# A change to a kernel

A Trainium2 kernel in raw Bass. Each change is traced through the code before it is run; then its result is given, and at the end why.

## The inputs

From the reference program:

~~~python
D_MODEL = 1024
BATCH = 1
SEQ = 256
DEPTH = 2
HEAD_DIM = 64
CONV_CH = D_MODEL // 4
FOX_HEADS = (D_MODEL // 4) // HEAD_DIM
DIL_HEADS = (D_MODEL // 2) // HEAD_DIM
FOX_W = FOX_HEADS * HEAD_DIM
DIL_W = DIL_HEADS * HEAD_DIM
CONV_K = 31
DIL_CONFIGS = ((128, 1), (512, 4), (2048, 16))
BLK = 128
ROPE_THETA = 10000.0
D_FF = 2816
ALPHA = (2 * DEPTH) ** 0.25
BETA = (8 * DEPTH) ** -0.25
LN_EPS = 1e-5
FORGET_BIAS_CENTER = 3.0
IN_WIDTHS = (CONV_CH, CONV_CH, FOX_W, FOX_W, FOX_W, FOX_HEADS, DIL_W, DIL_W, DIL_W)
IN_COLS = sum(IN_WIDTHS)
SPLIT_POINTS = tuple(int(v) for v in np.cumsum(IN_WIDTHS)[:-1])
kernel_name = "hymba_style_conv_fox_dilated_deepnorm"
_drawn_inputs = setup_inputs
def setup_inputs(seed: int = 0) -> dict:
    key = jax.random.key(seed)
    ks = jax.random.split(key, 12)
    f32 = jnp.float32
    x = jax.random.normal(ks[0], (BATCH, SEQ, D_MODEL), f32)
    w_in = jax.random.normal(ks[1], (DEPTH, D_MODEL, IN_COLS), f32) * D_MODEL ** -0.5
    w_o = jax.random.normal(ks[2], (DEPTH, D_MODEL, D_MODEL), f32) * (D_MODEL ** -0.5) * BETA
    forget_bias = FORGET_BIAS_CENTER + 0.5 * jax.random.normal(ks[3], (DEPTH, FOX_HEADS), f32)
    conv_w = jax.random.normal(ks[4], (DEPTH, CONV_K, CONV_CH), f32) * CONV_K ** -0.5
    conv_b = 0.02 * jax.random.normal(ks[5], (DEPTH, CONV_CH), f32)
    conv_ln_g = 1.0 + 0.02 * jax.random.normal(ks[6], (DEPTH, CONV_CH), f32)
    conv_ln_b = 0.02 * jax.random.normal(ks[7], (DEPTH, CONV_CH), f32)
    ffn_w_in = jax.random.normal(ks[8], (DEPTH, 2, D_MODEL, 2 * D_FF), f32) * D_MODEL ** -0.5
    ffn_w_out = jax.random.normal(ks[9], (DEPTH, 2, D_FF, D_MODEL), f32) * (D_FF ** -0.5) * BETA
    ln_g = 1.0 + 0.02 * jax.random.normal(ks[10], (DEPTH, 3, D_MODEL), f32)
    ln_b = 0.02 * jax.random.normal(ks[11], (DEPTH, 3, D_MODEL), f32)
    return {"x": x, "w_in": w_in, "w_o": w_o, "forget_bias": forget_bias,
            "conv_w": conv_w, "conv_b": conv_b, "conv_ln_g": conv_ln_g,
            "conv_ln_b": conv_ln_b, "ffn_w_in": ffn_w_in, "ffn_w_out": ffn_w_out,
            "ln_g": ln_g, "ln_b": ln_b}
def setup_inputs(seed=0):
    import zlib
    import numpy as np
    out = dict(_drawn_inputs(seed))
    spreads = {}
    factors = {'conv_b': 8.0, 'conv_ln_g': 22.221, 'conv_ln_b': 22.446, 'forget_bias': 26.488}
    for name, (base, spread) in spreads.items():
        noise = np.random.default_rng([zlib.crc32(name.encode()), seed]).standard_normal(out[name].shape)
        drawn = base * np.exp(spread * noise) if base else spread * noise
        out[name] = __import__('jax').numpy.asarray(drawn.astype(out[name].dtype))
    for name, factor in factors.items():
        out[name] = (out[name] * factor).astype(out[name].dtype)
    return out
~~~

## The kernel

This version passes the check below. Parts that the changes do not touch are left out, as marked.

~~~python
from contextlib import ExitStack
import numpy as np
import concourse.bass as bass
from concourse import mybir
F32 = mybir.dt.float32
F32R = mybir.dt.float32r
ALU = mybir.AluOpType
ACT = mybir.ActivationFunctionType
AX = mybir.AxisListType
P = 128
SEQ, D, DEPTH = 256, 1024, 2
T = SEQ // P
KT = D // P
BANK = 512
HALVES = D // BANK
HD = 64
CONV_CH, FOX_H, DIL_H, CONV_K = 256, 4, 8, 31
CB = CONV_CH // P
D_FF = 2816
CHUNK = 256
NCH = D_FF // CHUNK
ALPHA = (2 * DEPTH) ** 0.25
SCALE = (0.5, 1.0, 0.5)
EPS = 1e-5
MASKED = -(2.0 ** 100)
COL_CONV, COL_FQK, COL_FV = 0, 512, 1024
COL_CQ = COL_FV + FOX_H * HD + FOX_H
COL_CK, COL_CV = COL_CQ + DIL_H * HD, COL_CQ + 2 * DIL_H * HD
FVF = FOX_H * HD + FOX_H
FFN_UNITS = 3 * NCH
MIX_UNITS = 15
BASE = {0: 0, 1: FFN_UNITS, 2: FFN_UNITS + MIX_UNITS}
UNITS = 2 * FFN_UNITS + MIX_UNITS
RING = 3
# ... lines 35 to 71 stand in the diff
    inv = (1.0 / (np.float32(10000.0) ** (np.arange(0, HD, 2, dtype=np.float32) / np.float32(HD)))).astype(np.float32)
    ang = (pos[:, None] * inv[None, :]).astype(np.float32)
# ... lines 74 to 76 left out
    q, k = np.arange(SEQ)[:, None], np.arange(SEQ)[None, :]
    causal = k <= q
    count = (causal & (q - k <= 128)).astype(int) + (causal & ((q - k) % 4 == 0)) + (causal & ((q - k) % 16 == 0))
# ... lines 80 to 84 left out
    after = tri((q > k).astype(np.float32))
# ... lines 86 to 88 left out
def trunk(nc, x, w_in, w_o, ffn_in, ffn_out, ln_gb, conv_wb, rows, consts, out):
    with ExitStack() as ctx:
        def sb(name, shape, dt=F32):
            return ctx.enter_context(nc.sbuf_tensor(name, shape, dt))
        def sem(name):
            return ctx.enter_context(nc.semaphore(name))
        raw = sb("raw", [P, RING, SLOT])
# ... lines 96 to 100 left out
        yT_hi = sb("yT_hi", [P, KT, SEQ], F32R)
# ... lines 102 to 118 left out
        conv_u = sb("conv_u", [P, T, CONV_CH])
# ... lines 120 to 128 left out
        cv = sb("cv", [P, T, DIL_H * HD])
        fqT = sb("fqT", [P, FOX_H // 2, SEQ])
        fkT = sb("fkT", [P, FOX_H // 2, SEQ])
        fv = sb("fv", [P, T, FOX_H * HD])
        fz = sb("fz", [P, T, FOX_H])
        fe = sb("fe", [P, T, FOX_H])
        fl = sb("fl", [P, T, FOX_H])
        lf = sb("lf", [P, T, FOX_H])
        lg = sb("lg", [P, FOX_H, CAUSAL])
        prob = sb("prob", [P, 4, CAUSAL])
# ... lines 139 to 141 left out
        rden = sb("rden", [P, 2, T])
        bank = [ctx.enter_context(nc.psum_tensor(f"bank{i}", [P, BANK], F32)) for i in range(4)]
        ybank = [ctx.enter_context(nc.psum_tensor(f"ybank{i}", [P, BANK], F32)) for i in range(4)]
        at, view = 0, []
        for width in (P, P, P, CAUSAL, 2 * CAUSAL, T * 32, T * 64):
            view.append(cst[:, at:at + width])
            at += width
        ident, ones, tri_le, tri_after, masks, cos_t, sin_t = view
# ... lines 150 to 153 left out
        fbias = small[:, 2 * CONV_CH:2 * CONV_CH + FOX_H]
        per = {}
        def counted(name, n):
            s = sem(name)
            per[name] = n
            return s
# ... lines 160 to 162 left out
        unit_used = counted("unit_used", UNITS)
# ... lines 164 to 170 left out
        hT_psum = counted("hT_psum", 2)
        hT_hi_done = counted("hT_hi_done", 2 * NCH)
# ... lines 173 to 179 stand in the diff
        var_ready = counted("var_ready", 3 * T + T)
        rstd_ready = counted("rstd_ready", 3 * T + T)
# ... lines 182 to 187 left out
        proj_done = counted("proj_done", 6 * T)
        egate_ready = counted("egate_ready", T)
        u_ready = counted("u_ready", T)
        rope_mul = counted("rope_mul", 2 * T)
        rope_ready = counted("rope_ready", 2 * T)
        cv_ready = counted("cv_ready", T)
        fv_ready = counted("fv_ready", T)
        fz_ready = counted("fz_ready", T)
        lf_ready = counted("lf_ready", 1)
        fe_ready = counted("fe_ready", 1)
        fl_ready = counted("fl_ready", 2)
        lg_ready = counted("lg_ready", 1)
        uT_psum = counted("uT_psum", 1)
# ... lines 201 to 206 left out
        cln_ready = counted("cln_ready", T)
# ... lines 208 to 210 left out
        yaT_ready = counted("yaT_ready", 1)
        s_done = counted("s_done", HEADS)
# ... lines 213 to 220 stand in the diff
        y_hi_done = counted("y_hi_done", HEADS // 2)
        y_ready = counted("y_ready", HEADS // 2)
# ... lines 223 to 232 left out
        def count(s, l, k):
            return l * per[s.name] + k
# ... lines 235 to 240 left out
        def _(eng):
# ... lines 242 to 251 left out
            def load_ffn_in(l, w, u_static, u, half, c):
                wait_slot(l, u)
                s = u_static % RING
                for g in range(2):
                    dst = raw[:, s, 0:UNIT].rearrange("p (k g n) -> p k g n", k=4, g=2)[:, :, g, :]
                    src = ffn_in_v[bass.ds(2 * l + w, 1), g, :, 4 * half:4 * half + 4, bass.ds(c * CHUNK, CHUNK)]
                    eng.dma_start(dst, src.rearrange("a p k n -> (a p) k n")).then_inc(raw_loaded[s], 16)
            def load_ffn_out(l, w, u_static, u, c):
                wait_slot(l, u)
                s = u_static % RING
                for j in range(2):
                    dst = raw[:, s, 0:UNIT].rearrange("p (k n) -> p k n", k=2)[:, j, :]
                    src = ffn_out_v[bass.ds(2 * l + w, 1), :, bass.ds(2 * c + j, 1), :]
                    eng.dma_start(dst, src.rearrange("a p k n -> (a p) (k n)")).then_inc(raw_loaded[s], 16)
# ... lines 266 to 280 left out
            def load_unit(l, u, view, source):
                wait_slot(l, BASE[1] + u)
                k = source.shape[1] // 2
                for j in range(2):
                    eng.dma_start(view[:, j * k:j * k + k, :], source[:, j * k:j * k + k, :])\
                       .then_inc(raw_loaded[u % RING], 16)
            def mixer(l):
# ... lines 288 to 299 stand in the diff
                        eng.dma_start(small[:, :], rows[bass.ds(l, 1), 0, :].broadcast_to([P, rows.shape[2]]))\
                           .then_inc(small_loaded, 16)
                        eng.dma_start(cwb[:, :, :].rearrange("p c k -> p (c k)"),
                                      conv_wb[bass.ds(l, 1)].rearrange("a p n -> (a p) n")).then_inc(small_loaded, 16)
                for u, (k0, _) in WO_KT.items():
                    view = raw[:, u % RING, 0:UNIT].rearrange("p (k n) -> p k n", k=2)
# ... lines 306 to 310 left out
            def load_pieces(u):
                src = ffn_in[0, 0].rearrange("(k p) (g n) -> p k g n", p=P, g=2)
                for k in range(4):
                    dst = raw[:, u, k * BANK:(k + 1) * BANK].rearrange("p (g n) -> p g n", g=2)
                    eng.dma_start(dst, src[:, 4 * u + k, :, 0:CHUNK]).then_inc(piece_loaded[4 * u + k], 16)
# ... lines 316 to 328 left out
        def _(eng):
            def wait_unit(l, u):
                eng.wait_ge(lo_done, unit_count(l, u) + RING)
            def frees(first, signal):
                if signal is not None:
                    first.then_inc(signal, 1)
            def transposes(dst, blocks, last_unit=None):
                for n, blk in enumerate(blocks):
                    m = eng.transpose(dst[:, n * P:(n + 1) * P], blk, ident)
                    if n == 0:
                        frees(m, last_unit)
                return m
# ... lines 341 to 353 left out
            def project(dst, slot, half, t, width=BANK, kts=4, last_unit=None, parts=("hi", "lo"),
                        ks=None, onto=False):
                wh = w_hi[:, slot, 0:kts * width].rearrange("p (k n) -> p k n", k=kts)
                wl = w_lo[:, slot, 0:kts * width].rearrange("p (k n) -> p k n", k=kts)
                tok = slice(t * P, (t + 1) * P)
                for k in ks or range(kts):
                    kk = kts * half + k
                    if "hi" in parts:
                        m = eng.matmul(dst, xT_hi[:, kk, tok], wh[:, k, :], start=kk == 0 and not onto, stop=False,
                                       skip_group_check=onto)
                        if k == 0:
                            frees(m, last_unit)
                        m = eng.matmul(dst, xT_hi[:, kk, tok], wl[:, k, :], start=False, stop=False,
                                       skip_group_check=onto)
                    if "lo" in parts:
                        m = eng.matmul(dst, xT_lo[:, kk, tok], wh[:, k, :], start=False, stop=kk == KT - 1,
                                       skip_group_check=onto)
                return m
# ... lines 372 to 455 left out
            def ffn(l, w):
# ... lines 457 to 471 left out
                def gate_up(c, last_unit=None):
# ... lines 473 to 475 left out
                    if last_unit is not None:
                        gate_up_T(s[2], 0, 0, last_unit)
                        gate_up_T(s[2], 0, 1).then_inc(unit_used, 1)
                        hidden_T(l, w)
                    else:
                        gate_up_wide(s[2], 0, 0)
                        gate_up_wide(s[2], 0, 1).then_inc(unit_used, 1)
# ... lines 483 to 488 left out
                def chunk(c, last_unit=None):
# ... lines 490 to 493 left out
                    out_product(s[1], hT[0], 1).then_inc(unit_used, 1)
# ... lines 495 to 503 left out
                out_product(s[1], hT[0], 1, halves=(1,)).then_inc(unit_used, 1)
                out_product(s[2], hT[1], 1, ends=y_done)
# ... lines 506 to 516 stand in the diff
                        .then_inc(convT_psum, 1)
                    return
                fox = p >= DIL_H // 2
                n = p - fox * DIL_H // 2
                qs, ks = (fqT, fkT) if fox else (qT, kT)
# ... lines 522 to 531 left out
                for i in range(2 if fox else 0):
                    h = 2 * n + i
                    eng.wait_ge(lg_ready, count(lg_ready, l, 1))
                    eng.matmul(bank[i][:, 0:P], tri_le, lg[:, h, 0:P], start=False, stop=False, skip_group_check=True)
                    eng.matmul(bank[i][:, P:2 * P], ones, lg[:, h, 0:P], start=False, stop=False,
                               skip_group_check=True)
# ... lines 538 to 566 stand in the diff
                        m = eng.matmul(bank[3][i * HD:(i + 1) * HD, toks], v[:, t, (n + i) * HD:(n + i + 1) * HD],
                                       probT[:, i, cols], start=t == 0, stop=t == 1)
                m.then_inc(pv_done, 1)
            def project_T(slot, half, m, last_unit=None):
                wh = w_hi[:, slot, 0:UNIT].rearrange("p (k n) -> p k n", k=4)
                wl = w_lo[:, slot, 0:UNIT].rearrange("p (k n) -> p k n", k=4)
                dst, cols = ybank[m // 2][:, (m % 2) * SEQ:(m % 2 + 1) * SEQ], slice(m * P, (m + 1) * P)
                for k in range(4):
                    kk = 4 * half + k
                    e = eng.matmul(dst, wh[:, k, cols], xT_hi[:, kk, :], start=kk == 0 and m % 2 == 0, stop=False,
                                   skip_group_check=True)
                    if k == 0:
                        frees(e, last_unit)
                    eng.matmul(dst, wh[:, k, cols], xT_lo[:, kk, :], start=False, stop=False, skip_group_check=True)
                    e = eng.matmul(dst, wl[:, k, cols], xT_hi[:, kk, :], start=False, stop=kk == KT - 1,
                                   skip_group_check=True)
                return e
            def fill(l, u, t, half):
                s, part = u % RING, (u, t, half)
# ... lines 586 to 611 stand in the diff
                    yT = yT_hi[:, k0:k0 + 2, :], yT_lo[:, k0:k0 + 2, :]
                    m = out_product(s, yT, t, ends=y_done if u == 14 else None, halves=(half,),
                                    last_unit=unit_used if u == 11 and first else None)
                    if u < 14 and last:
                        m.then_inc(unit_used, 1)
            def rotated_T(l, which, last_unit):
                for n in which:
                    eng.wait_ge(rope_ready, count(rope_ready, l, n + 1))
                    if n == 1:
                        eng.wait_ge(uT_ready, count(uT_ready, l, 1))
                    if n >= 2:
                        eng.wait_ge(qkT_ready, count(qkT_ready, l, n - 1))
                    transposes(bank[3 - n % T], [qk[:, n % T, p * P:(p + 1) * P] for p in range(4)],
                               last_unit if n % T == 0 else None).then_inc(qk_psum, 1)
            def mixer(l):
                b = BASE[1]
                for t in range(T):
# ... lines 629 to 632 left out
                    if t == T - 1:
                        m.then_inc(unit_used, 1)
                    else:
# ... lines 636 to 668 stand in the diff
                        if lagged and i in (1, 2):
# ... lines 670 to 675 stand in the diff
            open_sums()
            eng.wait_ge(cst_loaded, 16)
# ... lines 678 to 680 left out
                ffn(l, 1)
        @block.scalar
# ... lines 683 to 689 stand in the diff
            def pieces_hi(u):
                for k in range(4):
                    cols = slice(k * BANK, (k + 1) * BANK)
                    eng.wait_ge(piece_loaded[4 * u + k], 16)
                    eng.activation(w_hi[:, u, cols], raw[:, u, cols], ACT.Copy)\
                       .then_inc(piece_hi if k < 3 else hi_done, 1)
            def stage_hi(l, j, tiles):
                for t in tiles:
                    for h in range(HALVES):
                        eng.wait_ge(xT_psum, count(xT_psum, l, 4 * j + 2 * t + h + 1))
                        eng.activation(xT_hi[:, 4 * h:4 * h + 4, t * P:(t + 1) * P],
                                       bank[2 + h][:, :].rearrange("p (k n) -> p k n", k=4), ACT.Copy)\
                           .then_inc(xT_hi_done, 1)
            def begin_sum(l, j, t):
# ... lines 704 to 711 stand in the diff
                    eng.wait_ge(xn_ready, count(xn_ready, l, 4 * j + 2 * t + h + 1))
                    eng.activation(ybank[2 * t + h][:, :], xn[:, t, h * BANK:(h + 1) * BANK], ACT.Copy,
                                   scale=ALPHA / SCALE[j]).then_inc(sum_begun, 1)
# ... lines 715 to 717 left out
            def halves_out(l, w, f, c, j):
                eng.wait_ge(gu_done, count(gu_done, l, f * T + j + 1 + c * T))
                eng.wait_ge(h_ready, count(h_ready, l, f * T + c * T))
                eng.activation(gate[:, j, :], bank[2 * j][:, 0:SEQ], ACT.Copy).then_inc(gate_copied, 1)
                eng.wait_ge(hT_ready, count(hT_ready, l, f + c))
                eng.activation(hid[:, j, :], bank[2 * j + 1][:, 0:SEQ], ACT.Copy).then_inc(up_copied, 1)
# ... lines 724 to 730 left out
            def hidden_hi(l, b, f, c, buf=0):
                eng.wait_ge(h_ready, count(h_ready, l, (f + 1) * T + c * T))
                if buf == 0:
                    eng.wait_ge(unit_used, unit_count(l, b + 3 * c + 1 + RING))
                eng.activation(hT[buf][0], hid[:, :, :], ACT.Copy).then_inc(hT_hi_done, 1)
            def ffn(l, w):
                b, f = BASE[2 * w], w * NCH
                first, last = l == w == 0, l == DEPTH - 1 and w == 1
# ... lines 739 to 776 left out
            def mixer(l):
                b = BASE[1]
                stage_hi(l, 1, (0,))
                split_hi(l, b, 2)
                stage_hi(l, 1, (1,))
                for t in range(T):
                    eng.wait_ge(proj_done, count(proj_done, l, t + 1))
# ... lines 784 to 807 stand in the diff
                def exponent(p, i):
                    h = 2 * p + i
                    eng.wait_ge(mx_ready, count(mx_ready, l, h + 1))
                    for t, cols in enumerate((slice(0, P), slice(P, CAUSAL))):
# ... lines 812 to 829 stand in the diff
                        if kind == "pair":
                            exponent(p, i)
                        if s == FQ_STEP:
# ... lines 833 to 848 stand in the diff
                    if s == CONV_SLOT + 1:
# ... lines 850 to 861 stand in the diff
            eng.dma_start(cst[:, 0:EARLY], consts[:, 0:EARLY]).then_inc(cst_loaded, 16)
# ... lines 863 to 868 left out
        @block.vector
# ... lines 870 to 876 stand in the diff
            def pieces_lo(u):
                for k in range(4):
                    cols = slice(k * BANK, (k + 1) * BANK)
# ... lines 880 to 894 left out
            def layer_norm(l, j, next_unit):
                def step(t, k):
                    return count(ln_step, l, 5 * (T * j + t) + k)
                for t in range(T):
                    for h in range(HALVES):
                        eng.wait_ge(y_done, count(y_done, l, HALVES * (T * j + t) + h + 1))
                        eng.bn_stats(stats[:, t, h, :], ybank[2 * t + h][:, :]).then_inc(ln_step, 1)
                    wait_apart(ln_step, step(t, 2), t)
                    eng.bn_aggr(mv[:, t, :], stats[:, t, :, :].rearrange("p a b -> p (a b)")).then_inc(ln_step, 1)
                    eng.wait_ge(ln_step, step(t, 3))
# ... lines 905 to 975 left out
            def gated_conv_input(l, t):
                eng.wait_ge(egate_ready, count(egate_ready, l, t + 1))
                eng.tensor_tensor(conv_u[:, t, :], bank[t][:, 0:CONV_CH], egate[:, t, :], ALU.mult)\
                   .then_inc(u_ready, 1)
            def rope(l, n):
                t, src = n % T, ybank[n]
                eng.wait_ge(proj_done, count(proj_done, l, T + n + 1))
                if n > 0:
                    eng.wait_ge(rope_ready, count(rope_ready, l, n))
                eng.tensor_tensor(rope_c[:, :].rearrange("p (g e) -> p g e", e=32),
                                  src[:, :].rearrange("p (g e) -> p g e", e=32),
                                  cos_t[:, t:t + 1, :].broadcast_to([P, 2 * DIL_H, 32]), ALU.mult)
                halves = dict(h=DIL_H, s=2)
                swapped = src[:, :].rearrange("p (h s e) -> p h s e", **halves)[:, :, ::-1, :]
                sin4 = sin_t[:, t, :].rearrange("p (h s e) -> p h s e", h=1, s=2).broadcast_to([P, DIL_H, 2, 32])
                eng.tensor_tensor(rope_s[:, :].rearrange("p (h s e) -> p h s e", **halves), swapped, sin4, ALU.mult)\
                   .then_inc(rope_mul, 1)
                if n >= T:
# ... lines 994 to 1001 stand in the diff
                        src, w = uT[:, cb, k:k + SEQ], cwb[:, cb, k:k + 1]
                        if k == 0:
                            eng.tensor_scalar(acc[:, cb, :], src, w, cwb[:, cb, CONV_K:CONV_K + 1], ALU.mult, ALU.add)\
                               .then_inc(conv_step, 1)
                        else:
                            eng.wait_ge(conv_step, count(conv_step, l, CB * (k - 1) + cb + 1))
                            eng.scalar_tensor_tensor(acc[:, cb, :], src, w, acc[:, cb, :], ALU.mult, ALU.add)\
                               .then_inc(conv_step, 1)
            def conv_norm_first(l):
                src = bank[0]
                eng.wait_ge(convT_psum, count(convT_psum, l, 1))
                for t in range(T):
                    eng.bn_stats(stats[:, t, 0, :], src[:, t * CONV_CH:(t + 1) * CONV_CH]).then_inc(cln_step, 1)
# ... lines 1015 to 1017 left out
                for t in range(T):
                    eng.wait_ge(cln_step, count(cln_step, l, T + t + 1))
                    eng.tensor_scalar(vareps[:, t:t + 1], mv[:, t, 1:2], EPS, None, ALU.add).then_inc(var_ready, 1)
                    eng.scalar_tensor_tensor(ya[:, t, :], src[:, t * CONV_CH:(t + 1) * CONV_CH], mv[:, t, 0:1], conv_g,
                                             ALU.subtract, ALU.mult).then_inc(cln_step, 1)
                for t in range(T):
                    eng.wait_ge(rstd_ready, count(rstd_ready, l, RSTD_CONV + t + 1))
# ... lines 1025 to 1039 stand in the diff
                    at = slice(CAUSAL * (h >= DIL_H) + cols.start, CAUSAL * (h >= DIL_H) + cols.stop)
                    e = eng.tensor_tensor_reduce(masked[:, h % 2, cols], bank[h % 2][:, cols], masks[:, at], 1.0,
                                                 3.0e38, ALU.add, ALU.min, negmax[:, h % 2, t:t + 1])
                e.then_inc(mx_ready, 1)
# ... lines 1044 to 1056 stand in the diff
                    eng.wait_ge(y_hi_done, count(y_hi_done, l, pair + 1))
                    eng.tensor_tensor(yT_lo[:, Y_KT[pair], :], bank[3][:, 0:SEQ], yT_hi[:, Y_KT[pair], :].bitcast(F32),
                                      ALU.subtract).then_inc(y_ready, 1)
            def mixer(l):
                b = BASE[1]
                eng.wait_ge(setup_done, 1)
                split_lo(l, b, 2)
# ... lines 1064 to 1117 stand in the diff
            eng.memset(uT[:, :, 0:CONV_K - 1], 0.0)
            for l in range(DEPTH):
# ... lines 1120 to 1165 left out
~~~

## The check

Each version is built for the chip and then run in the instruction-level simulator with its race detector on. The run must end, and the outputs must be finite and agree with the reference within bounds. A version can fail by a data race, a semaphore race, a deadlock, NaN or inf, wrong values, a read of memory that it has not written, or a refusal by the build. The simulator fills memory that was never written with NaN and refuses most reads of bytes that still belong to an earlier tile. The race detector takes semaphore waits and drains, with what follows from them, as order. Queue order serves between TensorE's matmuls and transposes, except in the row-tile case below; on another engine it does not order a compute instruction's write after an earlier compute instruction's read, whatever the distance. It also counts as data races, when nothing orders them, two engines on one PSUM bank and 32-partition quadrant, reads included; two matmuls from different row tiles of one tiling mode into one bank and quadrant; and two Pool instructions in which different Q7 cores both read or both write the same 16 partitions, the cores being counted from each operand's start partition. A wait on an engine's compute instruction covers its earlier compute instructions. Most reads of SBUF or PSUM bytes last written under another tensor's name are refused, padding included.

## Change 1, to the kernel above

~~~diff
--- before.py
+++ after.py
@@ -35,37 +35,37 @@
 UNIT = 4 * BANK
 SLOT = KT * FVF
 assert UNITS % RING == 0 and all(b % RING == 0 for b in BASE.values()) and SLOT >= UNIT
-SLOTS = [("pair", 0), ("pair", 1), ("pair", 2), ("pair", 3), ("pair", 4), ("conv", 0), ("pair", 5)]
+SLOTS = [("pair", 0), ("pair", 1), ("pair", 2), ("pair", 3), ("pair", 4), ("pair", 5), ("conv", 0)]
 CONV_SLOT = SLOTS.index(("conv", 0))
 STEPS = len(SLOTS) + 1
 HEADS = DIL_H + FOX_H
 PAIRS = HEADS // 2
-FILL = {0: ([(8, 0, 0), (8, 0, 1), (8, 1, 0), (8, 1, 1)], [], [], []),
-        1: ([(9, 0, 0)], [(9, 0, 1)], [(9, 1, 0)], []),
-        2: ([(9, 1, 1)], [(10, 0, 0)], [(10, 0, 1)], []),
-        3: ([(10, 1, 0)], [(10, 1, 1)], [(11, 1, 0)], []),
-        4: ([(11, 1, 1)], [(11, 0, 0)], [(11, 0, 1)], []),
+FILL = {0: ([(9, 0, 0), (9, 0, 1), (9, 1, 0)], [], [], []),
+        1: ([(9, 1, 1)], [], [(10, 0, 0)], []),
+        2: ([(10, 0, 1)], [(10, 1, 0)], [(10, 1, 1)], []),
+        3: ([], [(11, 1, 0)], [(11, 1, 1)], []),
+        4: ([(11, 0, 0)], [(11, 0, 1)], [], []),
         5: ([(12, 0, 0)], [(12, 0, 1)], [(12, 1, 0)], []),
-        6: ([(12, 1, 1)], [(13, 0, 0)], [(13, 0, 1)], []),
-        7: ([], [(13, 1, 0)], [], [(13, 1, 1), (14, 0, 0), (14, 0, 1), (14, 1, 0), (14, 1, 1)])}
+        6: ([], [], [], [(12, 1, 1)]),
+        7: ([(13, 0, 0), (13, 0, 1)], [(13, 1, 0), (13, 1, 1), (14, 0, 0), (14, 0, 1), (14, 1, 0), (14, 1, 1)], [], [])}
 ORDER = [part for step in range(STEPS) for group in FILL[step] for part in group]
-FIRST = {u: next(p for p in ORDER if p[0] == u) for u in range(8, 15)}
-LAST = {u: [p for p in ORDER if p[0] == u][-1] for u in range(8, 15)}
-HI_AT = {0: 10, 1: 11, 3: 12, 4: 13, 5: 14, 6: 15}
-FV_STEP, FL_STEP, LG_STEP, FQ_STEP = 1, 2, 3, 3
-BEGIN_AT = {2: 1, 4: 0}
-WO_KT = {11: (4, 5), 12: (6, 7), 13: (0, 1), 14: (2, 3)}
+FIRST = {u: next(p for p in ORDER if p[0] == u) for u in range(9, 15)}
+LAST = {u: [p for p in ORDER if p[0] == u][-1] for u in range(9, 15)}
+HI_AT = {0: 11, 2: 12, 4: 13, 5: 14, 6: 15}
+FQ_STEP = 3
+BEGIN_AT = {1: 1, 3: 0}
+WO_KT = {11: (4, 5), 12: (6, 7), 13: (2, 3), 14: (0, 1)}
 Y_KT = (4, 5, 6, 7, 2, 3)
 RSTD_AT, RSTD_CONV = (0, 4, 6), 2
 EARLY = P
 CAUSAL = 3 * P
 TAPS_AT = {}
 _tap = 1
-for _where, _n in [(("unit", 5), 5), (("unit", 6), 6), (("unit", 7), 7)] + \
-        [(("step", s), n) for s, n in enumerate((4, 1, 1, 2, 4))]:
+for _where, _n in [(("unit", 4), 3), (("unit", 6), 3), (("unit", 8), 5), (("unit", 9), 3)] + \
+        [(("step", s), n) for s, n in enumerate((3, 1, 4, 1, 4, 3))]:
     TAPS_AT[_where] = range(_tap, _tap + _n)
     _tap += _n
-assert len(ORDER) == 28 and len(TAPS_AT) == 8
+assert len(ORDER) == 24
 assert sum(len(r) for r in TAPS_AT.values()) == CONV_K - 1
 def consts_array():
     pos = np.arange(SEQ, dtype=np.float32)
@@ -173,7 +173,6 @@
         hT_ready = counted("hT_ready", 2 * NCH)
         sum_open = sem("sum_open")
         zeros_ready = sem("zeros_ready")
-        fv_zeroed = counted("fv_zeroed", T)
         sum_begun = counted("sum_begun", 3 * T * HALVES)
         y_done = counted("y_done", 3 * T * HALVES)
         ln_step = counted("ln_step", 3 * T * 5)
@@ -213,8 +212,7 @@
         mx_ready = counted("mx_ready", HEADS)
         exp_done = counted("exp_done", HEADS)
         rden_done = counted("rden_done", HEADS)
-        p_even = counted("p_even", PAIRS)
-        p_odd = counted("p_odd", PAIRS)
+        p_ready = counted("p_ready", HEADS)
         pT_psum = counted("pT_psum", HEADS)
         pT_ready = counted("pT_ready", HEADS)
         pv_done = counted("pv_done", PAIRS)
@@ -288,12 +286,12 @@
                 w_l = w_in_v[bass.ds(l, 1)].rearrange("a p k n -> (a p) k n")
                 o_l = w_o_v[bass.ds(l, 1)].rearrange("a p k n -> (a p) k n")
                 for g, col in enumerate((COL_CONV, COL_CQ, COL_CK, COL_CV, COL_FQK)):
-                    if col == COL_FQK:
+                    if col == COL_CV:
                         load_gb(l, 1)
-                        view = raw[:, 8 % RING, :].rearrange("p (k n) -> p k n", k=KT)
-                        load_unit(l, 8, view, w_l[:, :, COL_FV:COL_FV + FVF])
+                        view = raw[:, 6 % RING, :].rearrange("p (k n) -> p k n", k=KT)
+                        load_unit(l, 6, view, w_l[:, :, COL_FV:COL_FV + FVF])
                     for half in range(2):
-                        u = 2 * g + half + (col == COL_FQK)
+                        u = 2 * g + half + (g >= 3)
                         view = raw[:, u % RING, 0:UNIT].rearrange("p (k n) -> p k n", k=4)
                         load_unit(l, u, view, w_l[:, 4 * half:4 * half + 4, col:col + BANK])
                     if g == 0:
@@ -506,11 +504,10 @@
             def scores(l, s):
                 kind, p = SLOTS[s]
                 if s == 0:
-                    eng.wait_ge(cv_ready, count(cv_ready, l, T))
+                    eng.wait_ge(fv_ready, count(fv_ready, l, T))
+                    eng.wait_ge(fz_ready, count(fz_ready, l, T))
                 elif SLOTS[s - 1][0] == "pair":
                     eng.wait_ge(mx_ready, count(mx_ready, l, 2 * SLOTS[s - 1][1] + 2))
-                else:
-                    eng.wait_ge(cln_ready, count(cln_ready, l, T))
                 if kind == "conv":
                     eng.wait_ge(conv_step, count(conv_step, l, CB * CONV_K))
                     transposes(bank[0], [acc[:, cb, t * P:(t + 1) * P] for t in range(T) for cb in range(CB)])\
@@ -538,29 +535,24 @@
                     eng.matmul(bank[i][:, P:CAUSAL], tri_le, lg[:, h, P:CAUSAL], start=False, stop=True,
                                skip_group_check=True).then_inc(s_done, 1)
             def conv_y_T(l):
-                eng.wait_ge(pT_ready, count(pT_ready, l, 2 * PAIRS - 2))
+                eng.wait_ge(pT_ready, count(pT_ready, l, 2 * PAIRS))
                 eng.wait_ge(ya_ready, count(ya_ready, l, 1))
                 transposes(bank[2], [yb[:, t, cb * P:(cb + 1) * P] for cb in range(CB) for t in range(T)])\
                     .then_inc(yaT_psum, 1)
             def probs_T(l, p, i):
                 h = 2 * p + i
-                if i == 0:
-                    eng.wait_ge(p_even, count(p_even, l, p + 1))
-                else:
-                    eng.wait_ge(p_odd, count(p_odd, l, p + 1))
+                eng.wait_ge(p_ready, count(p_ready, l, h + 1))
                 if h > 0:
                     eng.wait_ge(pT_ready, count(pT_ready, l, h))
-                if p == PAIRS - 1:
-                    eng.wait_ge(yaT_ready, count(yaT_ready, l, 1))
                 transposes(bank[2], [prob[:, h % 4, j * P:(j + 1) * P] for j in range(3)]).then_inc(pT_psum, 1)
             def values(l, p):
                 eng.wait_ge(pT_ready, count(pT_ready, l, 2 * p + 2))
                 if p > 0:
                     eng.wait_ge(y_ready, count(y_ready, l, p))
                 if p >= DIL_H // 2:
-                    eng.wait_ge(fv_ready, count(fv_ready, l, T))
                     v, n = fv, 2 * p - DIL_H
                 else:
+                    eng.wait_ge(cv_ready, count(cv_ready, l, T))
                     v, n = cv, 2 * p
                 for t, (cols, toks) in enumerate(((slice(0, SEQ), slice(0, SEQ)), (slice(SEQ, CAUSAL), slice(P, SEQ)))):
                     for i in range(2):
@@ -586,26 +578,18 @@
                 first, last = part == FIRST[u], part == LAST[u]
                 if first:
                     wait_unit(l, BASE[1] + u)
-                if u == 8:
-                    if first:
-                        eng.wait_ge(fv_zeroed, count(fv_zeroed, l, T))
-                    m = project(ybank[2 + t][:, 0:FVF], s, 0, t, FVF, KT, ks=range(4 * half, 4 * half + 4), onto=True)
-                    if half == 1:
-                        m.then_inc(proj_done, 1)
-                elif u in (9, 10):
-                    if u == 9 and first:
-                        eng.wait_ge(rope_mul, count(rope_mul, l, T))
-                    m = project_T(s, u - 9, 2 * t + half, unit_used if u == 9 and first else None)
+                if u in (9, 10):
+                    m = project_T(s, u - 9, 2 * t + half)
                     if u == 10 and half == 1:
                         m.then_inc(proj_done, 1)
                     elif last:
                         m.then_inc(unit_used, 1)
                 else:
                     if first:
-                        if u == 13:
+                        if u == 14:
                             eng.wait_ge(yaT_ready, count(yaT_ready, l, 1))
                         else:
-                            eng.wait_ge(y_ready, count(y_ready, l, {11: 2, 12: 4, 14: 6}[u]))
+                            eng.wait_ge(y_ready, count(y_ready, l, {11: 2, 12: 4, 13: 6}[u]))
                     if u == 11 and half == 0:
                         eng.wait_ge(sum_begun, count(sum_begun, l, 4 + (2 if t == T - 1 else 4)))
                     k0 = WO_KT[u][0]
@@ -636,33 +620,34 @@
                         wait_unit(l, b + 1)
                     eng.wait_ge(xT_ready, count(xT_ready, l, 4 + 2 * t + 2))
                     project(bank[t][:, :], 1, 1, t).then_inc(proj_done, 1)
-                for g, dst in enumerate((ybank[0:2], ybank[2:4], bank[0:2]), 1):
-                    if g == 3:
-                        eng.wait_ge(u_ready, count(u_ready, l, T))
+                def halves(u, dst, last_unit=None, between=None):
                     for half in range(2):
-                        u = 2 * g + half
-                        wait_unit(l, b + u)
+                        wait_unit(l, b + u + half)
                         for t in range(T):
-                            m = project(dst[t][:, :], u % RING, half, t,
-                                        last_unit=unit_used if g == 1 and half == t == 0 else None)
+                            m = project(dst[t][:, :], (u + half) % RING, half, t,
+                                        last_unit=last_unit if half == t == 0 else None)
                             if half == 1:
                                 m.then_inc(proj_done, 1)
                         if half == 0:
                             m.then_inc(unit_used, 1)
-                        if g == 3 and half == 0:
-                            rotated_T(l, range(2, 4), None)
-                    if g == 1:
-                        eng.wait_ge(u_ready, count(u_ready, l, T))
-                        transposes(bank[2], [conv_u[:, t, cb * P:(cb + 1) * P] for cb in range(CB) for t in range(T)],
-                                   unit_used).then_inc(uT_psum, 1)
-                    elif g == 2:
-                        rotated_T(l, range(2), unit_used)
+                            if between is not None:
+                                between()
+                def conv_input_T():
+                    eng.wait_ge(u_ready, count(u_ready, l, T))
+                    transposes(bank[2], [conv_u[:, t, cb * P:(cb + 1) * P] for cb in range(CB) for t in range(T)])\
+                        .then_inc(uT_psum, 1)
+                halves(2, ybank[0:2], unit_used, conv_input_T)
+                halves(4, ybank[2:4], unit_used)
+                rotated_T(l, range(2), unit_used)
+                wait_unit(l, b + 6)
+                for t in range(T):
+                    project(bank[t][:, 0:FVF], 6 % RING, 0, t, FVF, KT).then_inc(proj_done, 1)
+                eng.wait_ge(rope_mul, count(rope_mul, l, 2 * T))
+                halves(7, ybank[2:4], unit_used, lambda: rotated_T(l, range(2, 4), None))
                 eng.wait_ge(setup_done, 1)
                 for s in range(STEPS):
                     if s < len(SLOTS):
                         scores(l, s)
-                    if s == CONV_SLOT + 1:
-                        conv_y_T(l)
                     groups = FILL[s]
                     lagged = s > 0 and SLOTS[s - 1][0] == "pair"
                     for i in range(4):
@@ -670,6 +655,8 @@
                             probs_T(l, SLOTS[s - 1][1], i - 1)
                         if lagged and i == 3:
                             values(l, SLOTS[s - 1][1])
+                        if s == CONV_SLOT + 1 and i == 1:
+                            conv_y_T(l)
                         for part in groups[i]:
                             fill(l, *part)
             eng.sem_inc(unit_used, RING - 1)
@@ -683,7 +670,7 @@
         def _(eng):
             def split_hi(l, b, u, c=0):
                 s = (b + u) % RING
-                width = SLOT if b == BASE[1] and u == 8 and isinstance(c, int) else UNIT
+                width = SLOT if b == BASE[1] and u == 6 and isinstance(c, int) else UNIT
                 eng.wait_ge(raw_loaded[s], slot_load(l, b + u, c))
                 eng.wait_ge(unit_used, unit_count(l, b + u + 3 * c))
                 eng.activation(w_hi[:, s, 0:width], raw[:, s, 0:width], ACT.Copy).then_inc(hi_done, 1)
@@ -704,8 +691,7 @@
                 if j == 1 and t == 0:
                     eng.wait_ge(qkT_ready, count(qkT_ready, l, 2 * T + 2))
                 elif j == 1:
-                    eng.wait_ge(fv_ready, count(fv_ready, l, T))
-                    eng.wait_ge(fz_ready, count(fz_ready, l, T))
+                    eng.wait_ge(cv_ready, count(cv_ready, l, T))
                 elif l == j == 0:
                     eng.wait_ge(sum_open, 1)
                 for h in range(HALVES):
@@ -784,24 +770,40 @@
                     eng.activation(egate[:, t, :], bank[t][:, CONV_CH:2 * CONV_CH], ACT.Sigmoid)\
                        .then_inc(egate_ready, 1)
                     split_hi(l, b, 3 + t)
-                split_hi(l, b, 5)
                 eng.wait_ge(uT_psum, count(uT_psum, l, 1))
                 eng.activation(uT[:, :, CONV_K - 1:], bank[2][:, :].rearrange("p (c n) -> p c n", c=CB), ACT.Copy)\
                    .then_inc(uT_ready, 1)
+                split_hi(l, b, 5)
                 split_hi(l, b, 6)
                 split_hi(l, b, 7)
-                for n in range(2 * T):
+                def rotated_out(n):
                     t = n % T
-                    if n == T:
-                        split_hi(l, b, 8)
                     eng.wait_ge(qk_psum, count(qk_psum, l, n + 1))
                     dst = (qT, kT)[n // T]
                     eng.activation(dst[:, :, t * P:(t + 1) * P], bank[3 - t][:, :].rearrange("p (k n) -> p k n", k=4),
                                    ACT.Copy, scale=-HD ** -0.5 if n < T else 1.0).then_inc(qkT_ready, 1)
+                rotated_out(0)
+                rotated_out(1)
+                split_hi(l, b, 8)
+                for t in range(T):
+                    eng.wait_ge(proj_done, count(proj_done, l, 3 * T + t + 1))
+                    eng.activation(fv[:, t, :], bank[t][:, 0:FOX_H * HD], ACT.Copy).then_inc(fv_ready, 1)
                 split_hi(l, b, 9)
-                for t in range(T):
-                    eng.wait_ge(proj_done, count(proj_done, l, 3 * T + t + 1))
-                    eng.activation(cv[:, t, :], bank[t][:, :], ACT.Copy).then_inc(cv_ready, 1)
+                eng.wait_ge(fe_ready, count(fe_ready, l, 1))
+                eng.activation(fl[:, :, :], fe[:, :, :], ACT.Exp).then_inc(fl_ready, 1)
+                eng.wait_ge(fl_ready, count(fl_ready, l, 1))
+                eng.activation(fl[:, :, :], fl[:, :, :], ACT.Ln, bias=1.0).then_inc(fl_ready, 1)
+                rotated_out(2)
+                rotated_out(3)
+                split_hi(l, b, 10)
+                eng.wait_ge(lf_ready, count(lf_ready, l, 1))
+                for h in range(FOX_H):
+                    for t, cols in enumerate((slice(0, P), slice(P, CAUSAL))):
+                        e = eng.activation(lg[:, h, cols], tri_after[:, cols], ACT.Copy, scale=lf[:, t, h:h + 1])
+                e.then_inc(lg_ready, 1)
+                for t in range(T):
+                    eng.wait_ge(proj_done, count(proj_done, l, 4 * T + t + 1))
+                    eng.activation(cv[:, t, :], ybank[2 + t][:, :], ACT.Copy).then_inc(cv_ready, 1)
                 def probs_out(p, i):
                     eng.wait_ge(pT_psum, count(pT_psum, l, 2 * p + i + 1))
                     eng.activation(probT[:, i, :], bank[2][:, 0:CAUSAL], ACT.Copy).then_inc(pT_ready, 1)
@@ -812,18 +814,9 @@
                         e = eng.activation(prob[:, h % 4, cols], masked[:, i, cols], ACT.Exp, scale=-1.0,
                                            bias=negmax[:, i, t:t + 1], accum_out=den[:, i, t:t + 1])
                     e.then_inc(exp_done, 1)
-                def normalise_even(p):
-                    h = 2 * p
-                    eng.wait_ge(rden_done, count(rden_done, l, h + 1))
-                    for t, cols in enumerate((slice(0, P), slice(P, CAUSAL))):
-                        e = eng.activation(prob[:, h % 4, cols], prob[:, h % 4, cols], ACT.Copy,
-                                           scale=rden[:, 0, t:t + 1])
-                    e.then_inc(p_even, 1)
                 for s in range(STEPS):
                     kind, p = SLOTS[s] if s < len(SLOTS) else ("none", 0)
                     lagged = s > 0 and SLOTS[s - 1][0] == "pair"
-                    if s in BEGIN_AT and BEGIN_AT[s] == 0:
-                        begin_sum(l, 1, 0)
                     for i in range(2):
                         if lagged:
                             probs_out(SLOTS[s - 1][1], i)
@@ -833,16 +826,12 @@
                             eng.wait_ge(proj_done, count(proj_done, l, 5 * T + i + 1))
                             eng.activation((fqT, fkT)[i][:, :, :], ybank[i][:, :].rearrange("p (k n) -> p k n", k=2),
                                            ACT.Copy, scale=(-HD ** -0.5, 1.0)[i]).then_inc(qkT_ready, 1)
-                        if s == FV_STEP:
-                            eng.wait_ge(proj_done, count(proj_done, l, 4 * T + i + 1))
-                            eng.activation(fv[:, i, :], ybank[2 + i][:, 0:FOX_H * HD], ACT.Copy).then_inc(fv_ready, 1)
-                    if s == FL_STEP:
-                        eng.wait_ge(fe_ready, count(fe_ready, l, 1))
-                        eng.activation(fl[:, :, :], fe[:, :, :], ACT.Exp).then_inc(fl_ready, 1)
-                        eng.wait_ge(fl_ready, count(fl_ready, l, 1))
-                        eng.activation(fl[:, :, :], fl[:, :, :], ACT.Ln, bias=1.0).then_inc(fl_ready, 1)
-                    if kind == "pair":
-                        normalise_even(p)
+                    if s in BEGIN_AT:
+                        begin_sum(l, 1, BEGIN_AT[s])
+                    if lagged:
+                        pair = SLOTS[s - 1][1]
+                        eng.wait_ge(pv_done, count(pv_done, l, pair + 1))
+                        eng.activation(yT_hi[:, Y_KT[pair], :], bank[3][:, 0:SEQ], ACT.Copy).then_inc(y_hi_done, 1)
                     if s == CONV_SLOT:
                         eng.wait_ge(cln_ready, count(cln_ready, l, T))
                         eng.activation(yb[:, :, :], ya[:, :, :], ACT.Silu).then_inc(ya_ready, 1)
@@ -850,12 +839,6 @@
                         eng.wait_ge(yaT_psum, count(yaT_psum, l, 1))
                         eng.activation(yT_hi[:, 0:CB, :], bank[2][:, :].rearrange("p (k n) -> p k n", k=CB), ACT.Copy)\
                            .then_inc(yaT_hi_done, 1)
-                    if s in BEGIN_AT and BEGIN_AT[s] == 1:
-                        begin_sum(l, 1, 1)
-                    if lagged:
-                        pair = SLOTS[s - 1][1]
-                        eng.wait_ge(pv_done, count(pv_done, l, pair + 1))
-                        eng.activation(yT_hi[:, Y_KT[pair], :], bank[3][:, 0:SEQ], ACT.Copy).then_inc(y_hi_done, 1)
                     if s in HI_AT:
                         split_hi(l, b, HI_AT[s])
                 split_hi(l, b, 16)
@@ -870,7 +853,7 @@
         def _(eng):
             def split_lo(l, b, u, c=0):
                 s = (b + u) % RING
-                width = SLOT if b == BASE[1] and u == 8 and isinstance(c, int) else UNIT
+                width = SLOT if b == BASE[1] and u == 6 and isinstance(c, int) else UNIT
                 eng.wait_ge(hi_done, count(hi_done, l, b + u + 1 + 3 * c))
                 eng.tensor_tensor(w_lo[:, s, 0:width], raw[:, s, 0:width], w_hi[:, s, 0:width].bitcast(F32),
                                   ALU.subtract).then_inc(lo_done, 1)
@@ -994,8 +977,6 @@
                     eng.wait_ge(qk_psum, count(qk_psum, l, n - T + 1))
                 eng.wait_ge(rope_mul, count(rope_mul, l, n + 1))
                 eng.tensor_tensor(qk[:, n % T, :], rope_c[:, :], rope_s[:, :], ALU.add).then_inc(rope_ready, 1)
-                if n >= T:
-                    eng.memset(src[:, 0:FVF], 0.0).then_inc(fv_zeroed, 1)
             def taps(l, which):
                 for k in which:
                     for cb in range(CB):
@@ -1025,15 +1006,17 @@
                     eng.wait_ge(cln_step, count(cln_step, l, 2 * T + t + 1))
                     eng.scalar_tensor_tensor(ya[:, t, :], ya[:, t, :], rstd[:, t:t + 1], conv_b, ALU.mult, ALU.add)\
                        .then_inc(cln_ready, 1)
+            def gate_sums(l):
+                for t in range(T):
+                    eng.wait_ge(proj_done, count(proj_done, l, 3 * T + t + 1))
+                    eng.tensor_tensor(fz[:, t, :], bank[t][:, FOX_H * HD:FVF], fbias, ALU.add).then_inc(fz_ready, 1)
+                eng.wait_ge(fz_ready, count(fz_ready, l, T))
+                eng.scalar_tensor_tensor(fe[:, :, :], fz[:, :, :], -1.0, fz[:, :, :], ALU.mult, ALU.min)\
+                   .then_inc(fe_ready, 1)
             def log_gates(l):
                 eng.wait_ge(fl_ready, count(fl_ready, l, 2))
                 eng.scalar_tensor_tensor(lf[:, :, :], fz[:, :, :], 0.0, fl[:, :, :], ALU.min, ALU.subtract)\
                    .then_inc(lf_ready, 1)
-                eng.wait_ge(lf_ready, count(lf_ready, l, 1))
-                for h in range(FOX_H):
-                    for t, cols in enumerate((slice(0, P), slice(P, CAUSAL))):
-                        e = eng.tensor_scalar(lg[:, h, cols], tri_after[:, cols], lf[:, t, h:h + 1], None, ALU.mult)
-                e.then_inc(lg_ready, 1)
             def mask_and_max(l, h):
                 eng.wait_ge(s_done, count(s_done, l, h + 1))
                 for t, cols in enumerate((slice(0, P), slice(P, CAUSAL))):
@@ -1044,13 +1027,12 @@
             def inverse(l, h):
                 eng.wait_ge(exp_done, count(exp_done, l, h + 1))
                 eng.reciprocal(rden[:, h % 2, :], den[:, h % 2, :]).then_inc(rden_done, 1)
-            def normalise_odd(l, p):
-                h = 2 * p + 1
+            def normalise(l, h):
                 eng.wait_ge(rden_done, count(rden_done, l, h + 1))
                 for t, cols in enumerate((slice(0, P), slice(P, CAUSAL))):
-                    e = eng.tensor_scalar(prob[:, h % 4, cols], prob[:, h % 4, cols], rden[:, 1, t:t + 1], None,
+                    e = eng.tensor_scalar(prob[:, h % 4, cols], prob[:, h % 4, cols], rden[:, h % 2, t:t + 1], None,
                                           ALU.mult)
-                e.then_inc(p_odd, 1)
+                e.then_inc(p_ready, 1)
             def y_split_lo(l, s):
                 if s >= 2 and SLOTS[s - 2][0] == "pair":
                     pair = SLOTS[s - 2][1]
@@ -1064,54 +1046,49 @@
                 for t in range(T):
                     gated_conv_input(l, t)
                     split_lo(l, b, 3 + t)
-                split_lo(l, b, 5)
-                rope(l, 0)
-                rope(l, 1)
-                split_lo(l, b, 6)
                 eng.wait_ge(small_loaded, count(small_loaded, l, 32))
                 eng.wait_ge(uT_ready, count(uT_ready, l, 1))
                 taps(l, range(1))
-                taps(l, TAPS_AT["unit", 5])
+                taps(l, TAPS_AT["unit", 4])
+                split_lo(l, b, 5)
+                rope(l, 0)
+                split_lo(l, b, 6)
+                rope(l, 1)
+                taps(l, TAPS_AT["unit", 6])
                 split_lo(l, b, 7)
                 rope(l, 2)
-                taps(l, TAPS_AT["unit", 6][:2])
                 rope(l, 3)
-                taps(l, TAPS_AT["unit", 6][2:])
                 split_lo(l, b, 8)
-                taps(l, TAPS_AT["unit", 7])
+                gate_sums(l)
+                taps(l, TAPS_AT["unit", 8])
                 split_lo(l, b, 9)
+                log_gates(l)
+                taps(l, TAPS_AT["unit", 9])
+                split_lo(l, b, 10)
                 for s in range(STEPS):
                     kind, p = SLOTS[s] if s < len(SLOTS) else ("none", 0)
+                    y_split_lo(l, s)
                     if kind == "pair":
                         mask_and_max(l, 2 * p)
                         mask_and_max(l, 2 * p + 1)
-                    y_split_lo(l, s)
                     if s == CONV_SLOT:
                         conv_norm_first(l)
-                    if s - 1 in HI_AT:
+                    if s - 1 in HI_AT and s < CONV_SLOT:
                         split_lo(l, b, HI_AT[s - 1])
                     step_taps = TAPS_AT.get(("step", s), ())
                     if kind == "pair":
                         inverse(l, 2 * p)
+                        normalise(l, 2 * p)
                         taps(l, step_taps[:1])
                         inverse(l, 2 * p + 1)
-                        normalise_odd(l, p)
+                        normalise(l, 2 * p + 1)
                         taps(l, step_taps[1:])
-                    if s == FV_STEP:
-                        for t in range(T):
-                            eng.wait_ge(fv_ready, count(fv_ready, l, t + 1))
-                            eng.tensor_tensor(fz[:, t, :], ybank[2 + t][:, FOX_H * HD:FVF], fbias, ALU.add)\
-                               .then_inc(fz_ready, 1)
-                        eng.wait_ge(fz_ready, count(fz_ready, l, T))
-                        eng.scalar_tensor_tensor(fe[:, :, :], fz[:, :, :], -1.0, fz[:, :, :], ALU.mult, ALU.min)\
-                           .then_inc(fe_ready, 1)
-                    if s == LG_STEP:
-                        log_gates(l)
                     if s == CONV_SLOT + 1:
+                        split_lo(l, b, 14)
                         eng.wait_ge(yaT_hi_done, count(yaT_hi_done, l, 1))
                         eng.tensor_tensor(yT_lo[:, 0:CB, :], bank[2][:, :].rearrange("p (k n) -> p k n", k=CB),
                                           yT_hi[:, 0:CB, :].bitcast(F32), ALU.subtract).then_inc(yaT_ready, 1)
-                y_split_lo(l, STEPS)
+                        split_lo(l, b, 15)
                 layer_norm(l, 1, BASE[2] + 1)
             eng.sem_inc(lo_done, RING)
             eng.memset(hid[:, :, :], 0.0).then_inc(zeros_ready, 1)
~~~

### Trace

**Step 1. The diff in order.**
- Tables: `conv` becomes slot 6. `FILL` drops unit 8 and has 24 parts. `HI_AT`, `BEGIN_AT`, `WO_KT` and `TAPS_AT` change.
- Semaphores: `fv_zeroed`, `p_even` and `p_odd` go; `p_ready` comes, `HEADS` per layer.
- Loader: the forget/value weights become unit 6 (raw slot 0, 2080 wide), cv 7 and 8, fq/fk 9 and 10.
- `scores`, `conv_y_T`, `probs_T`, `values`, `fill`: changed waits. `yaT_ready` now gates unit 14.
- TensorE mixer: `halves`, `conv_input_T`; fv projected into `bank[0:2]`, cv into `ybank[2:4]`.
- ScalarE: split width for unit 6; `begin_sum` waits `cv_ready`; `rotated_out`, fv copies from `bank[t]`, Exp/Ln, `lg`, cv copies; `normalise_even` gone.
- VectorE: the zeroing memset gone; `gate_sums` reads `bank[t]`; `lg` gone; `normalise` does both heads; new order of splits, taps and ropes.

**Step 2. Table counts.** `FILL` holds 3+2+3+2+2+3+1+8 = 24 parts, six units of four. Taps: 3+3+5+3 before the steps and 3+1+4+1+4+3 in them, 14+16 = 30 = `CONV_K - 1`. Both assertions hold. Loader indices: g=3 gives `2*3+half+1` = 7, 8 and g=4 gives 9, 10, with 6 loaded first, so loads run 0 to 10 in order. The fv view is `KT*FVF` = 2080 = `SLOT`.

**Step 3. Does `unit_used` still count each unit?** Unit 0 is signalled at `t == T - 1`, unit 1 by the first matmul of `halves(2, ...)`, 2 after its half 0, 3 by the first of `halves(4, ...)`, 4 after its half 0, 5 by `rotated_T(l, range(2), unit_used)`, 6 by the first of `halves(7, ...)`, 7 after its half 0. Unit 8 has no visible signal. In the passing version the printed signals leave unit 7 without one, at the same place, between the cv projection and the next filled unit; the signal must lie in the omitted part of `scores` (522 to 531). The removed `unit_used if u == 9 and first` belonged to the old unit 8, which has moved. Unit 9 is signalled by its last part, 10 by the first of 11, 11 to 13 by their last. The total fits.

**Step 4. Does the prologue deadlock?** TensorE stops in `conv_input_T` at `u_ready` 2. VectorE gives that after `split_lo` 3, which needs `split_hi` 3, which needs unit 0 used. `split_hi` 4 needs unit 1 used, already signalled by the first matmul of unit 2. ScalarE then waits `uT_psum`, produced by the transposes. `split_hi` 7 needs unit 4 used; `split_hi` 8 needs unit 5 used, signalled by the transpose for n = 0 after `rope_ready` 1. VectorE runs `rope(l, 0)` after `split_lo` 5. `rope(l, 2)` needs `qk_psum` 1, sent before TensorE waits `rope_mul` 4. Each wait has a producer ahead of it, so no cycle appears.

**Step 5. May fv overwrite `bank[0]` and `bank[1]`?** They held the conv projection, read by the Sigmoid and by `gated_conv_input`. TensorE has waited `u_ready` 2, and VectorE waited `egate_ready` before each product. Both readers are finished. `kts=8`, `half=0` gives `start=kk == 0`, `stop=kk == 7`, 260 fp32 columns in one bank. `proj_done` reaches 7 for t=0 and 8 for t=1, which equals `3 * T + t + 1`.

**Step 6. Who reads `bank[t]` after that?** ScalarE runs:
`eng.wait_ge(proj_done, count(proj_done, l, 3 * T + t + 1))` and
`eng.activation(fv[:, t, :], bank[t][:, 0:FOX_H * HD], ACT.Copy).then_inc(fv_ready, 1)`.
VectorE, in `gate_sums`, runs the same wait and then
`eng.tensor_tensor(fz[:, t, :], bank[t][:, FOX_H * HD:FVF], fbias, ALU.add).then_inc(fz_ready, 1)`.
Layer 0, t=0: both wait for `proj_done` 7. ScalarE reads columns 0 to 255 of `bank[0]`, VectorE columns 256 to 259, on all 128 partitions. The columns are disjoint, but the bank and all four quadrants are the same. The Trainium skill's PSUM page states that two engines accessing one bank and quadrant collide, reads against reads included and disjoint columns included.

**Step 7. Could another wait order those two reads?** VectorE's preceding work is `split_lo(l, b, 8)`, whose `hi_done` wait covers ScalarE only through `split_hi(l, b, 8)`. That split stands before the fv copies in ScalarE's program, so the copies are outside what it covers. The first later ScalarE event VectorE waits for is `split_hi` 9, in `split_lo(l, b, 9)`, after `gate_sums`. In the other direction, ScalarE first learns of `gate_sums` from `fe_ready`, after both fv copies. The removed code had `eng.wait_ge(fv_ready, count(fv_ready, l, t + 1))` in front of the VectorE read; no replacement is printed. The pair is unordered for t=0 and again for t=1.

**Step 8. The rest of the new banks.** cv into `ybank[2:4]` starts after `rope_mul` 4, so both rope products have read it. ScalarE alone reads it, then `begin_sum(l, 1, 1)` waits `cv_ready`. `scores` at s=0 waits `fv_ready` and `fz_ready`, which closes both readers against the score matmuls. fq/fk land in `ybank[0:2]` at steps 0 to 2, are copied at step 3, and `begin_sum(l, 1, 0)` waits for those copies.

**Step 9. Steps 0 to 7.** `split_hi` 12 at s=2 needs unit 9 used, finished at step 1. 13 at s=4 needs unit 10 used, signalled at step 3. 14 at s=5 needs unit 11 used, finished at step 4. 15 at s=6 needs unit 12 used, filled last at step 6 after `values`, whose `pv_done` ScalarE has already awaited. Unit 11 wants `y_ready` 2, given at VectorE step 3; unit 12 wants 4, at step 5; unit 13 wants 6, at step 7 before the blocking `yaT_hi_done`. `conv_y_T` awaits `pT_ready` 12 before writing `bank[2]`. `split_lo` 14 precedes the conv split, so unit 14 can start. No cycle here.

**Step 10. Softmax changes.** `normalise` waits `rden_done` for its own head, and `probs_T` waits `p_ready` h+1. For odd and even heads the one VectorE stream increments in head order. ScalarE's `lg` waits `lf_ready`, and every `lg` write precedes the single `lg_ready`. These close.

**Step 11. Weighing.** Progress, counts and tile mapping hold as far as the printed lines show. The fault met first is the pair of reads of `bank[0]`, then `bank[1]`, by ScalarE and VectorE after the same `proj_done` value. No wait orders them on any schedule, so the detector should report a PSUM bank conflict in layer 0. The forecast is a data race.

Verdict before the run: it fails with a data race (chance of passing: 4 in 100).

### Result

The version failed with a data race.

~~~text
PsumBankConflict: PSUM bank conflict (core 0): DVE READ(bank0) and the earlier Activation READ(bank0) both use PSUM bank 0, partitions 0-31, and nothing orders them: the earlier instruction is Activation instruction #137 and engine DVE is only synchronized with Activation instructions through #136.
Prior Instruction I-3871 : ACT Activation wait:S[proj_done]>=7 out=[dt.float32@fv_set:[[512, 128], [1, 256]]] in=[dt.float32@bank0_set:[[512, 128], [1, 256]], 0, 1, 0] func=ActivationFunctionType.Copy  update:S[fv_ready]++1
Current Instruction I-4841 : DVE TensorTensor wait:S[proj_done]>=7 out=[dt.float32@fz_set:[[8, 128], [1, 4]]] in=[dt.float32@bank0_set+256:[[512, 128], [1, 4]], dt.float32@small_set+512:[[516, 128], [1, 4]]] op=AluOpType.add  update:S[fz_ready]++1
  F
~~~

## Trying a fix

Steps 6 and 7 found it: Activation #137, I-3871, copies `fv` from bank0 at `proj_done` 7; DVE I-4841 adds `fbias` at the same count, synchronized only through #136. `gate_sums` must await that tile's `fv_ready`, which cures `bank[0]` and `bank[1]` alike.

~~~diff
--- before.py
+++ after.py
@@ -1009,5 +1009,5 @@
             def gate_sums(l):
                 for t in range(T):
-                    eng.wait_ge(proj_done, count(proj_done, l, 3 * T + t + 1))
+                    eng.wait_ge(fv_ready, count(fv_ready, l, t + 1))
                     eng.tensor_tensor(fz[:, t, :], bank[t][:, FOX_H * HD:FVF], fbias, ALU.add).then_inc(fz_ready, 1)
                 eng.wait_ge(fz_ready, count(fz_ready, l, T))
~~~

`fv_ready` t+1 follows the ScalarE read of `bank[t]`, which itself awaited the projection, so both the matmuls and the copy precede the VectorE read. ScalarE reaches both copies before it waits for `fe_ready`, so no cycle arises, and the counts stay the same. The remaining risk is a fault behind this one in the reordered steps or the left-out lines; the printed waits there appear to close, so a pass is likely. Chance of passing: 88 in 100.

The patched version passed the check.

The run confirms that no fault stands behind this one in the simulator; the patched version was not run on a chip. The patch cures the fault for both banks, though no run tested the `bank[1]` wait alone. It gives up any overlap between the `fv` copy and the `fz` read of the same bank, which the rule forbids. A ScalarE wait for `fz_ready` t+1 before each `fv` copy would order them too.

## Why change 1 failed

The deciding rule comes from the Trainium skill's PSUM page: two engines may not access one bank and quadrant at once, reads and disjoint columns included. That page measured ScalarE-read with VectorE-read raising `PSUM_COLLISION` and returning wrong data, so overlap would harm a chip. Before the change, `eng.wait_ge(fv_ready, count(fv_ready, l, t + 1))` stood ahead of the VectorE read.

The trace in hindsight. Steps 6 and 7 decided it, and both hold.

Step 3 rested on left-out lines for unit 8's `unit_used` signal, "must lie in the omitted part of `scores`". The patched version's pass settles the doubts of steps 3, 4 and 9 about progress for the simulator, since it shares those lines and its run ended; it does not show where the signal stands. The t=1 conflict on `bank[1]` was never reported by a run; the message names `bank0`. No second fault showed.

To carry over. When a PSUM result moves to another bank and its readers are rewritten, check that any two engines that access one bank and quadrant, reads included, are ordered by waits, directly or through other engines, since a shared wait on the producer does not order two readers, even for disjoint columns.
